# A change to a kernel

A Trainium2 kernel in raw Bass. Each change is traced through the code before it is run; then its result is given, and at the end why.

## The inputs

From the reference program:

~~~python
D_MODEL = 1024
BATCH = 1
SEQ = 128
DEPTH = 1
DEC_BATCH = 1
DEC_SEQ = 512
PAST_LEN = 128
GRID_W = 64
N_HEADS_M = 8
HEAD_DIM_M = 128
D_MLSTM = N_HEADS_M * HEAD_DIM_M
CHUNK = 64
POOL_WINDOWS = (2, 4, 8, 16)
N_POOL_GROUPS = 4
POOL_GROUP_DIM = 128
D_POOL = N_POOL_GROUPS * POOL_GROUP_DIM
N_EXPERT_GROUPS = 4
EXPERTS_PER_GROUP = 4
N_EXPERTS = N_EXPERT_GROUPS * EXPERTS_PER_GROUP
D_EXPERT = 512
TOP_K_IN_GROUP = 2
IN_SPLITS = (D_MLSTM, D_MLSTM, D_MLSTM, D_MLSTM, 4 * N_HEADS_M, D_POOL, D_MODEL, D_MODEL)
D_IN = 4 * D_MLSTM + 4 * N_HEADS_M + D_POOL + 2 * D_MODEL
GATE_OFFSET = 4 * D_MLSTM
EPS = 1e-6
NEG = -1e30
kernel_name = "hybrid_mlstm_pool_hiermoe_diffusion_step"
~~~

The reference program's inputs, by name, type and shape:

~~~text
x_prompt: float32 [1, 128, 1024]
x_sample: float32 [1, 512, 1024]
state_C: float32 [1, 1, 2, 8, 128, 128]
state_n: float32 [1, 1, 2, 8, 128]
state_m: float32 [1, 1, 2, 8]
c: float32 [1, 1024]
c_ctx: float32 [1024]
w_mod: float32 [1, 1024, 6144]
b_mod: float32 [1, 6144]
g_norm1: float32 [1, 1024]
w_in: float32 [1, 1024, 6688]
b_in: float32 [1, 6688]
gn_gain: float32 [1, 1024]
w_pool_grp: float32 [1, 4, 128, 128]
pool_scale: float32 [1, 512]
w_proj_a: float32 [1, 1024, 1024]
w_proj_b: float32 [1, 512, 1024]
w_out: float32 [1, 1024, 1024]
g_norm2: float32 [1, 1024]
w_router_grp: float32 [1, 1024, 4]
b_router_grp: float32 [1, 4]
w_router_exp: float32 [1, 1024, 4, 4]
b_router_exp: float32 [1, 4, 4]
w_exp_gate: float32 [1, 16, 1024, 512]
w_exp_up: float32 [1, 16, 1024, 512]
w_exp_down: float32 [1, 16, 512, 1024]
g_final: float32 [1024]
~~~

## The kernel

This version passes the check below. Parts that the changes do not touch are left out, as marked.

~~~python
import concourse.bass as bass
from concourse import mybir
from contextlib import ExitStack
import numpy as np
F32 = mybir.dt.float32
F32R = mybir.dt.float32r
I32 = mybir.dt.int32
ALU = mybir.AluOpType
ACT = mybir.ActivationFunctionType
AX = mybir.AxisListType.X
P = 128
D = 1024
KT = D // P
TC, TL = 128, 512
T = TC + TL
NT = T // P
NL = TL // P
HALF = T // 2
H = 8
# ... lines 20 to 27 left out
CH = 2048
NRAW = 4
EG, EE = 4, 4
NE = EG * EE
DE = 512
FT = DE // P
SLOTS = 128
# ... lines 35 to 37 left out
ERAW, ESPL = 4, 3
# ... lines 39 to 44 left out
N_O, N_G, N_B, N_A, N_OUT = 4, 8, 2, 4, 4
# ... lines 46 to 50 left out
AT_O = AT_MOD2 + N_MOD2
AT_G = AT_O + N_O
AT_B = AT_G + N_G
AT_A = AT_B + N_B
AT_OUT = AT_A + N_A
C_ID, C_ONE, C_FWD, C_BWD, C_STRICT, C_IOTA, C_NEGF, C_NEGB = (P * i for i in range(8))
# ... lines 57 to 61 left out
C_END = C_EPS + 1
# ... lines 63 to 65 left out
        self.eng, self.sem, self.base, self.n = eng, sem, 0, 0
    def on(self, ins):
        ins.then_inc(self.sem, 1)
        self.n += 1
    def wait(self):
        self.eng.wait_ge(self.sem, self.base + self.n)
    def do(self, ins):
        self.on(ins)
        self.wait()
    def enter(self, base):
        self.base, self.n = base, 0
def layer_kernel(nc, x_d, c_d, wst_d, wg_d, bg_d, col_d, wpool_d, wr_d, br_d, st_d, m0_d, cst_d,
                 rcnt_d, wexp_d, y_d, so_d, mo_d):
    ctx = ExitStack()
    with ctx:
        base = -(-nc.sbuf_base // 32) * 32
        ctx.enter_context(nc.sbuf_tensor("arena", [P, 207 * 256], F32))
        def at(name, kib, shape, dt=F32):
            return nc.alloc_sbuf_tensor_at(name, shape, dt, offset=base + int(kib * 1024))
        def sem(name):
            return ctx.enter_context(nc.semaphore(name))
        cst = at("cst", 0, [P, C_END])
        ident, ones = cst[:, C_ID:C_ID + P], cst[:, C_ONE:C_ONE + P]
        iota = cst[:, C_IOTA:C_IOTA + P]
        eps = cst[:, C_EPS:C_EPS + 1]
        col = at("col", 4.25, [P, W_END])
        mod = at("mod", 4.875, [P, 48, 2])
        gain = at("gain", 5.25, [P, KT, 2])
# ... lines 94 to 108 left out
        wr = at("wr", 7.25, [P, KT, EG + NE])
        br = at("br", 7.875, [P, EG + NE])
        raw = [at(f"raw{s}", 8 + 8 * s, [P, CH]) for s in range(NRAW)]
        whi = [at(f"whi{s}", 40 + 16 * s, [P, CH], F32R) for s in range(2)]
        wlo = [at(f"wlo{s}", 48 + 16 * s, [P, CH], F32R) for s in range(2)]
        hhi = at("hhi", 72, [P, KT, T], F32R)
        hlo = at("hlo", 92, [P, KT, T], F32R)
        hn = at("hn", 112, [P, KT, T])
# ... lines 117 to 121 left out
        TMP = 182.75
# ... lines 123 to 134 left out
        S = at("S", 51, [P, 20 * P])
# ... lines 136 to 146 left out
        TH = at("TH", 132, [P, 2 * KT, T])
# ... lines 148 to 154 left out
        mgh = at("mgh", 112, [P, KT, T], F32R)
        mgl = at("mgl", TMP, [P, KT, T], F32R)
        xres = at("xres", 132, [P, KT, T])
# ... lines 158 to 164 stand in the diff
        selT = at("selT", 61, [P, 2, T], F32R)
        th = at("th", 66, [P, DE])
        act_ = at("act", 68, [P, DE])
        aTh = at("aTh", 70, [P, FT, SLOTS], F32R)
# ... lines 169 to 173 left out
        tkh = at("tkh", 152, [P, NT, D], F32R)
        tkl = at("tkl", 172, [P, NT, D], F32R)
        wtok = at("wtok", 195, [P, NT, NE])
        rank = at("rank", 195.5, [P, NT, NE + 2])
        RT = 196
        lg = at("lg", RT, [P, NT, EG + NE])
        r5 = at("r5", RT + 0.5, [P, 12, NT])
        goh = at("goh", RT + 1, [P, NT, EG])
        les = at("les", RT + 1.125, [P, NT, EE])
        o1 = at("o1", RT + 1.25, [P, NT, EE])
        o2 = at("o2", RT + 1.375, [P, NT, EE])
# ... lines 185 to 192 stand in the diff
            return ps[:, 2 * (e % 4):2 * (e % 4) + 2, 0:HALF]
        def halves(ap):
            return ap.rearrange("p (a n) -> p a n", a=2)
        def f32(t):
            return t.bitcast(F32)
        d_const, d_x, d_st, d_pool, d_wp, d_xr = (sem(n) for n in (
            "d_const", "d_x", "d_st", "d_pool", "d_wp", "d_xr"))
        raw_full = [sem(f"raw_full{s}") for s in range(NRAW)]
        raw_free = [sem(f"raw_free{s}") for s in range(NRAW)]
        hi_ready = sem("hi_ready")
        blk_ready, blk_free = sem("blk_ready"), sem("blk_free")
        s_csil, s_sq, s_ssq, s_rstd, s_hn, s_hhi, s_hlo = (sem(n) for n in (
            "s_csil", "s_sq", "s_ssq", "s_rstd", "s_hn", "s_hhi", "s_hlo"))
        s_wgh, s_wgl, s_gps, s_gate, s_lsg, s_grow, s_gtok = (sem(n) for n in (
            "s_wgh", "s_wgl", "s_gps", "s_gate", "s_lsg", "s_grow", "s_gtok"))
        s_init, s_mrow, s_modT = sem("s_init"), sem("s_mrow"), sem("s_modT")
        s_pick, s_qst, s_kst, s_m, s_kw, s_sc, s_sev, s_tdg, s_exp, s_p, s_pv, s_nm = (
            sem(n) for n in ("s_pick", "s_qst", "s_kst", "s_m", "s_kw", "s_sc", "s_sev", "s_tdg",
                             "s_exp", "s_p", "s_pv", "s_nm"))
        m_free, qc5_free, qc1_free, pv6_free, pv7_free = (sem(n) for n in (
            "m_free", "qc5_free", "qc1_free", "pv6_free", "pv7_free"))
        s_o, s_hd, s_yh, s_yl = (sem(n) for n in ("s_o", "s_hd", "s_yh", "s_yl"))
        s_pool, s_ybh, s_mg, s_mgh, s_mgl, s_xr = (sem(n) for n in (
            "s_pool", "s_ybh", "s_mg", "s_mgh", "s_mgl", "s_xr"))
        s_sq2, s_ssq2, s_rs2, s_h2, s_lg, s_ex, s_am, s_rk, s_tkp, s_tk, s_tkl, s_cnt = (sem(n) for n in (
            "s_sq2", "s_ssq2", "s_rs2", "s_h2", "s_lg", "s_ex", "s_am", "s_rk", "s_tkp", "s_tk",
            "s_tkl", "s_cnt"))
        e_full = [sem(f"e_full{s}") for s in range(ERAW)]
        e_free = [sem(f"e_free{s}") for s in range(ERAW)]
        e_hi, e_mm = sem("e_hi"), sem("e_mm")
        e_th, e_act, e_sel, e_selp, e_selT, e_cmb, e_add, e_gat, e_aTp = (sem(n) for n in (
            "e_th", "e_act", "e_sel", "e_selp", "e_selT", "e_cmb", "e_add", "e_gat", "e_aTp"))
# ... lines 225 to 230 stand in the diff
        v_head, v_item, a_head = sem("dve_head_steps"), sem("dve_item_steps"), sem("act_loop_steps")
        block = ctx.enter_context(nc.Block())
        E_V, E_G8, E_U, E_O, E_Y, E_TH, E_PL, E_B, E_A, E_OUT, E_END = (
            16, 32, 33, 37, 45, 53, 69, 73, 81, 89, 97)
        CV, CU, CO, CTH, CB, CA, COUT = 8, 12, 14, 18, 26, 28, 32
# ... lines 236 to 239 left out
        def _(sp):
# ... lines 241 to 246 left out
            for s in range(NRAW):
                sp.sem_inc(raw_free[s], 1)
            for s in range(ERAW):
                sp.sem_inc(e_free[s], 1)
# ... lines 251 to 254 left out
            sp.wait_ge(blk_ready, E_OUT)
            for s in range(ERAW):
                if s == ERAW - 1:
                    sp.wait_ge(blk_ready, E_END)
                sp.dma_start(eraw[s][:, :], wexp_d[0, s, :, :]).then_inc(e_full[s], 16)
# ... lines 260 to 273 left out
        @block.gpsimd
        def _(gp):
# ... lines 276 to 281 stand in the diff
            def pick_rows(h):
                for d in range(2):
                    row = cst[0:R16, bass.ds(h + (C_ID + d * H), 1)]
                    gp.tensor_tensor(pick[d][:, :], ones[0:R16, :], row.broadcast_to([R16, P]),
# ... lines 286 to 290 left out
            gp.wait_ge(pv7_free, 1 + 3 * H)
# ... lines 292 to 295 left out
            gp.wait_ge(s_nm, H)
            gp.wait_ge(d_pool, 16)
            for g, w in enumerate(WIN):
# ... lines 299 to 339 left out
                st.do(gp.tensor_tensor(CP[1 - src][:, 0:TC], cs, rcnt[:, g, 0:TC], ALU.mult))
                st.do(gp.tensor_tensor(U[:, g, 0:TC], CP[1 - src][:, 0:TC], U[:, g, 0:TC],
                                       ALU.subtract))
            gp.dma_start(wpool[:, :, :], wpool_d).then_inc(d_wp, 16)
# ... lines 344 to 354 stand in the diff
            act.sem_inc(blk_free, 4)
            st = Steps(act, a_steps)
            def split_hi(slot, use, p):
                act.wait_ge(raw_full[slot], (use + 1) * 16)
                act.activation(whi[p][:, :], raw[slot][:, :], ACT.Copy).then_inc(hi_ready, 1)
            def inv_rms(out, in_, n, sem_):
                st.do(act.activation(out, in_, ACT.Ln, bias=eps, scale=1.0 / n))
                act.activation(out, out, ACT.Exp, scale=-0.5).then_inc(sem_, 1)
            act.wait_ge(d_const, 16 * N_SMALL)
            act.activation(csil[:, :, 2:4], cin[:, :, :], ACT.Tanh, scale=0.5).then_inc(s_csil, 1)
            act.activation(wgh[:, :, :], wgr[:, :, :], ACT.Copy).then_inc(s_wgh, 1)
            act.wait_ge(d_x, 16)
            for k in range(KT):
                act.activation(hn[:, k, :], xT[:, k, :], ACT.Square).then_inc(s_sq, 1)
            act.wait_ge(s_ssq, 1)
# ... lines 370 to 380 left out
            act.activation(halves(gI[:, :]), ps[0:R16, 6:8, 0:HALF], ACT.Identity,
                           bias=bg[0:R16, :]).then_inc(s_gate, 1)
            act.activation(halves(gF[:, :]), ps[32:32 + R16, 6:8, 0:HALF], ACT.Identity,
                           bias=bg[32:32 + R16, :]).then_inc(s_gate, 1)
# ... lines 385 to 388 left out
            with act.Fori(0, N_QK // NRAW) as i:
                for j in range(NRAW):
                    split_hi((j + 1) % NRAW, i + AT_QK // NRAW + (j + 1) // NRAW, (j + 1) % 2)
                    for b in range(2):
                        e = 2 * j + b
                        act.wait_ge(blk_ready, i * 8 + e + 1)
                        act.activation(halves(QK[:, i * 8 + e, :]), pair(e), ACT.Identity,
                                       bias=col[:, bass.ds(i * 8 + e + B_IN, 1)])\
# ... lines 397 to 404 left out
            for v in range(H):
# ... lines 406 to 409 left out
                act.activation(halves(vst[v % 2][:, :]), pair(e), ACT.Identity,
                               bias=col[:, 16 + v:17 + v]).then_inc(blk_free, 1)
# ... lines 412 to 427 left out
            for j in range(N_U):
# ... lines 429 to 431 left out
                for b in range(2):
                    e = E_U + 2 * j + b
                    act.wait_ge(blk_ready, e + 1)
                    act.activation(halves(U[:, 2 * j + b, :]), pair(e), ACT.Identity,
                                   bias=col[:, 24 + 2 * j + b:25 + 2 * j + b]).then_inc(blk_free, 1)
            act.wait_ge(s_gtok, 1)
            def scores_weights(i, hp, last=False):
                h, dg, off = i * 2 + hp, DG[hp], OFF[hp]
                def off_exp(d, j, o, t0, n):
                    act.activation(off[d][:, o:o + n], ps[:, 2 + d, t0:t0 + n], ACT.Exp,
                                   bias=a_tok[:, j + 1, bass.ds(h + d * H, 1)])
# ... lines 443 to 460 left out
                for d in range(2):
                    act.activation(kw[hp][d][:, :], ps[:, 4, 2 * P:3 * P], ACT.Copy,
                                   scale=ws_tok[:, bass.ds(h + d * H, 1)]).then_inc(s_kw, 1)
# ... lines 464 to 466 left out
                if not last:
                    act.activation(kst[:, :], QK[:, h + (H + 1), :], ACT.Copy).then_inc(s_kst, 1)
            def final_state(i, hp):
                h = i * 2 + hp
                act.wait_ge(s_pv, h * 6 + 6)
                act.activation(stC[:, :, h, :], ps[:, 7, 0:2 * V1].rearrange(
                    "p (d n) -> p d n", n=V1), ACT.Copy).then_inc(pv7_free, 1)
            def mod_row(i, hp):
                c1 = AT_MOD2 + 2 * hp + 1
                act.wait_ge(raw_free[c1 % NRAW], i + c1 // NRAW + 2)
                act.activation(mrow[:, :], ps[0:4, 0, 0:2 * P], ACT.Copy).then_inc(s_mrow, 1)
            act.activation(kst[:, :], QK[:, H, :], ACT.Copy).then_inc(s_kst, 1)
# ... lines 479 to 486 left out
                mod_row(i + 1, 0)
            i = H // 2 - 1
# ... lines 489 to 497 stand in the diff
                for b in range(2):
                    e, f = E_O + 2 * j + b, 2 * j + b
                    act.wait_ge(blk_ready, e + 1)
                    act.activation(halves(O[:, f, :]), pair(e), ACT.Tanh, scale=0.5,
                                   bias=col[:, 28 + f:29 + f]).then_inc(blk_free, 1)
# ... lines 503 to 506 left out
            with act.Fori(0, N_G // NRAW) as i:
                for j in range(NRAW):
                    c = AT_G + j + 1
                    split_hi(c % NRAW, i + c // NRAW, (j + 1) % 2)
                    for b in range(2):
                        f = 2 * j + b
                        act.wait_ge(blk_ready, i * 8 + E_TH + f + 1)
                        act.activation(halves(TH[:, i * 8 + f, :]), pair(E_TH + f), ACT.Tanh,
                                       scale=0.5, bias=col[:, bass.ds(i * 8 + 36 + f, 1)])\
                           .then_inc(blk_free, 1)
            for g in range(NG):
                act.wait_ge(blk_ready, E_PL + g + 1)
                act.activation(halves(ybh[:, g, :]), pair(E_PL + g), ACT.Copy,
                               scale=col[:, P_S + g:P_S + g + 1]).then_inc(s_ybh, 1)
            split_hi((AT_B + 1) % NRAW, (AT_B + 1) // NRAW, 1)
            for k in range(KT):
                act.activation(hhi[:, k, :], Y[:, k, :], ACT.Copy, scale=half_gn[:, k:k + 1])\
                   .then_inc(s_yh, 1)
# ... lines 525 to 538 stand in the diff
            def expert_hi(c, n=0, used=True):
                act.wait_ge(e_full[c % ERAW], (n * (ECH // ERAW) + c // ERAW + 1) * 16)
                if used:
# ... lines 542 to 561 stand in the diff
                               ps[:, 4 + 2 * a:6 + 2 * a, :], ACT.Copy).then_inc(e_xgh, 1)
            def tanh_gate(x, n):
                act.wait_ge(e_mm, n * ECH + 4 * x + 4)
                act.activation(th[:, :], ps[:, 0, :], ACT.Tanh, scale=0.5).then_inc(e_th, 1)
            def act_hi(x, n):
                act.wait_ge(e_aTp, n * 2 + x + 1)
                act.activation(aTh[:, :, :].rearrange("p f n -> p (f n)"), ps[:, 0, :],
                               ACT.Copy).then_inc(e_aTh, 1)
            def out_hi(x, n):
# ... lines 571 to 573 left out
                act.activation(yh[:, x, :].rearrange("p (a n) -> p a n", a=2), ps[:, 2:4, :],
                               ACT.Copy, scale=wslot[:, x:x + 1]).then_inc(e_yh, 1)
# ... lines 576 to 613 left out
        def _(dve):
            st = Steps(dve, v_steps)
            def split_lo(slot, p, ci):
                dve.wait_ge(hi_ready, ci + 1)
                dve.tensor_tensor(wlo[p][:, :], raw[slot][:, :], f32(whi[p][:, :]), ALU.subtract)\
                   .then_inc(raw_free[slot], 1)
            def by(ap, shape):
                return ap.broadcast_to(shape)
# ... lines 622 to 648 left out
            def modulate(dst, src, k, shift):
                return [dve.tensor_scalar(dst[:, k, a:b], src[:, k, a:b], gain[:, k, c:c + 1],
                                          mod[:, shift + k, c:c + 1], ALU.mult, ALU.add)
                        for c, a, b in ((0, 0, TC), (1, TC, T))]
# ... lines 653 to 720 left out
            def products(i, hp):
                h, dg, off = i * 2 + hp, DG[hp], OFF[hp]
                dve.wait_ge(s_sev, h * 5 + 5)
                for d in range(2):
# ... lines 725 to 728 left out
                    ins = dve.tensor_tensor(diag, diag, S[:, :].rearrange(
# ... lines 730 to 733 left out
                    for j in (range(0, 3), range(1, 4))[d]:
                        o = (OFF_F, OFF_B)[d][j - d]
                        t0, n = ((j + 1) * P, (3 - j) * P) if d == 0 else (0, j * P)
                        ins = dve.tensor_tensor(off[d][:, o:o + n], off[d][:, o:o + n],
# ... lines 738 to 760 left out
            def outputs(i, hp, last=False):
# ... lines 762 to 778 left out
                if not last:
                    dve.tensor_copy(qst[:, :], QK[:, h + 1, TC:T]).then_inc(s_qst, 1)
                assert hs.n == HEAD_STEPS, hs.n
            dve.tensor_copy(qst[:, :], QK[:, 0, TC:T]).then_inc(s_qst, 1)
# ... lines 783 to 791 left out
            i = H // 2 - 1
            exponents(i, 1)
            numerators(i, 0)
            products(i, 1)
# ... lines 796 to 804 stand in the diff
            for t in range(NT):
                hv = Vt[:, t, :, 0:DH]
                st.do(dve.tensor_tensor(tmp, hv, hv, ALU.mult))
                ins = dve.tensor_reduce(hss[:, t, :], tmp, AX, ALU.add)
                if t < NT - 1:
                    st.do(ins)
                else:
                    ins.then_inc(s_hd, 1)
# ... lines 813 to 820 left out
            for k in range(KT):
                e = E_Y + k
                dve.wait_ge(blk_free, 4 + E_Y)
                dve.wait_ge(blk_ready, e + 1)
# ... lines 825 to 832 left out
            for g in range(NG):
                dve.wait_ge(s_ybh, g + 1)
                dve.scalar_tensor_tensor(halves(ybl[:, g, :]), pair(E_PL + g),
                                         col[:, P_S + g:P_S + g + 1], halves(f32(ybh[:, g, :])),
                                         ALU.mult, ALU.subtract).then_inc(blk_free, 1)
            split_lo((AT_B + 1) % NRAW, 1, CB + 1)
            for k in range(KT):
                dve.wait_ge(s_yh, k + 1)
                dve.scalar_tensor_tensor(hlo[:, k, :], Y[:, k, :], half_gn[:, k:k + 1],
                                         f32(hhi[:, k, :]), ALU.mult, ALU.subtract).then_inc(s_yl, 1)
                e = E_B + k
                dve.wait_ge(blk_ready, e + 1)
# ... lines 845 to 851 left out
            for k in range(KT):
                e = E_A + k
                dve.wait_ge(blk_free, 4 + E_B + k + 1)
                dve.wait_ge(blk_ready, e + 1)
                dve.scalar_tensor_tensor(halves(TH[:, KT + k, :]), halves(TH[:, KT + k, :]), 1.0,
                                         pair(e), ALU.add, ALU.mult).then_inc(blk_free, 1)
                dve.wait_ge(blk_free, 4 + e + 1)
                dve.tensor_tensor(TH[:, k, :], TH[:, k, :], TH[:, KT + k, :], ALU.add)\
# ... lines 860 to 870 stand in the diff
                e = E_OUT + k
                dve.wait_ge(blk_ready, e + 1)
                pa, pb = ps[:, 2 * (e % 4), :], ps[:, 2 * (e % 4) + 1, :]
                for j, (c, src, a, b) in enumerate(((0, pa[:, 0:TC], 0, TC),
# ... lines 875 to 879 left out
                dve.sem_inc(blk_free, 1)
                dve.sem_inc(s_xr, 1)
                if k in (0, 2):
                    ci = COUT + 2 + k // 2
                    split_lo((AT_OUT + 2 + k // 2) % NRAW, ci % 2, ci)
            def expert_lo(c, n=0):
                dve.wait_ge(e_hi, n * ECH + c + 1)
                dve.tensor_tensor(elo[c % ESPL][:, :], eraw[c % ERAW][:, :],
                                  f32(ehi[c % ESPL][:, :]), ALU.subtract)\
                   .then_inc(e_free[c % ERAW], 1)
# ... lines 890 to 903 stand in the diff
            def first_max(out, vals, mx):
                st.do(dve.tensor_tensor(t5[:, :, :], vals, over(mx, 4), ALU.is_equal))
                wt = cst[:, C_WT:C_WT + 4 * NT].rearrange("p (t n) -> p t n", n=4)
# ... lines 907 to 914 stand in the diff
            dve.tensor_tensor(t4[:, :, :], gl, over(gm, EG), ALU.subtract).then_inc(s_ex, 1)
            first_max(goh[:, :, :], gl, gm)
            le = lg[:, :, EG:].rearrange("p t (g e) -> p t g e", g=EG)
            st.do(dve.tensor_tensor(t16[:, :, :, :], le, by(goh[:, :, :].unsqueeze(3),
# ... lines 919 to 925 left out
            st.do(dve.tensor_reduce(v2, les[:, :, :], AX, ALU.max))
            dve.tensor_tensor(ed, v2, v1, ALU.subtract).then_inc(s_ex, 1)
            first_max(o2[:, :, :], les[:, :, :], v2)
# ... lines 929 to 938 stand in the diff
            st.do(dve.tensor_scalar(wa, wa, 0.5, None, ALU.mult))
            st.do(dve.tensor_tensor(wb, wa, ed, ALU.mult))
            st.on(dve.tensor_tensor(o1[:, :, :], o1[:, :, :], over(wa, EE), ALU.mult))
            st.do(dve.tensor_tensor(o2[:, :, :], o2[:, :, :], over(wb, EE), ALU.mult))
            st.do(dve.tensor_tensor(o1[:, :, :], o1[:, :, :], o2[:, :, :], ALU.add))
# ... lines 944 to 972 stand in the diff
                          for x in (xgh, xgl))
                dve.tensor_tensor(lo, ps[:, 4 + 2 * a:6 + 2 * a, :], f32(hi), ALU.subtract)\
                   .then_inc(e_xgl, 1)
# ... lines 976 to 991 left out
            def act_lo(x, n):
                dve.wait_ge(e_aTh, n * 2 + x + 1)
                dve.tensor_tensor(aTl[:, :, :].rearrange("p f n -> p (f n)"), ps[:, 0, :],
                                  f32(aTh[:, :, :]).rearrange("p f n -> p (f n)"),
                                  ALU.subtract).then_inc(e_aTl, 1)
            def out_lo(x, n):
                dve.wait_ge(e_yh, n * 2 + 3 + x)
                dve.scalar_tensor_tensor(yl[:, x, :].rearrange("p (a n) -> p a n", a=2),
# ... lines 1000 to 1006 stand in the diff
            rounds = dve.value_load(rounds_i[0:1, 0:1], min_val=1, max_val=ROUNDS)
            with dve.Fori(0, rounds) as r:
# ... lines 1009 to 1042 left out
            for k in range(KT):
                dve.scalar_tensor_tensor(yout[:, k, :], xres[:, k, :], col[:, G_F + k:G_F + k + 1],
                                         rs2[:, :], ALU.mult, ALU.mult).then_inc(s_yo, 1)
        @block.tensor
        def _(pe):
            def mm(out, lhsT, rhs, start, stop):
                return nc.tensor.matmul(out, lhsT, rhs, start=start, stop=stop)
            def three(groups, lh, ll, rh, rl, start, stop):
                for l, r, a, b in ((lh, rh, start, False), (lh, rl, False, False),
                                   (ll, rh, False, stop)):
                    for out, cut in groups:
                        last = mm(out, l, cut(r), a, b)
# ... lines 1055 to 1074 stand in the diff
                    last = mm(out, csil[:, k, 2 - 2 * c2:6 - 2 * c2],
# ... lines 1076 to 1081 stand in the diff
                q = c // 2
# ... lines 1083 to 1094 stand in the diff
                                           ident[0:4, 0:4])
            last.then_inc(s_modT, 1)
            pe.wait_ge(s_wgl, 1)
# ... lines 1098 to 1107 left out
            def v_rows(v, e):
# ... lines 1109 to 1114 left out
                last.then_inc(blk_ready, 1)
# ... lines 1116 to 1164 left out
            def values(i, hp, last=False):
# ... lines 1166 to 1184 left out
                for b in range(2):
                    ins = mm(ps[:, 5, 4 * b:4 * b + 4], mrow[:, b * P:(b + 1) * P], ident[0:4, 0:4],
# ... lines 1187 to 1205 left out
                for d in range(2):
                    ins = mm(ps[:, 7, d * V1:(d + 1) * V1], kw[hp][d][:, :], Vt[:, 0, h, :],
# ... lines 1208 to 1233 left out
            for k in range(H):
# ... lines 1235 to 1241 left out
                last.then_inc(blk_ready, 1)
# ... lines 1243 to 1247 left out
            for g in range(NG):
# ... lines 1249 to 1253 left out
                last.then_inc(blk_ready, 1)
            pe.wait_ge(blk_free, 4 + E_B)
            for j in range(N_B):
                dense(AT_B + j, j % 2, E_B + 4 * j, rh=ybh, rl=ybl, kt=NG)
# ... lines 1258 to 1279 stand in the diff
                for k in range(KT):
# ... lines 1281 to 1296 stand in the diff
                    out = ps[:, 4 + k // 2, (k % 2) * 2 * SLOTS:(k % 2 + 1) * 2 * SLOTS]
                    for t in range(NT):
                        for src in (tkh, tkl):
                            last = mm(out, src[:, t, k * P:(k + 1) * P], sel[:, t, :],
# ... lines 1301 to 1318 left out
            def chunk(c, n):
                pe.wait_ge(e_free[c % ERAW], n * (ECH // ERAW) + c // ERAW + 2)
# ... lines 1321 to 1326 stand in the diff
                        last = three([(ps[:, c // 2, :], lambda w, k=k: w[:, k * DE:(k + 1) * DE])],
                                     xgh[:, kk, x * SLOTS:(x + 1) * SLOTS],
                                     xgl[:, kk, x * SLOTS:(x + 1) * SLOTS], hi, lo,
# ... lines 1330 to 1348 left out
            pe.wait_ge(s_tkl, NT)
            pe.wait_ge(e_sel, 1)
            gather()
            pe.wait_ge(s_cnt, 1)
            rounds = pe.value_load(rounds_i[0:1, 0:1], min_val=1, max_val=ROUNDS)
# ... lines 1354 to 1360 stand in the diff
                        combine(n * KT, k)
                    inner_T(0, n)
# ... lines 1363 to 1378 left out
                    pe.wait_ge(e_sel, n + 2)
# ... lines 1380 to 1383 left out
                    down(1, n)
            pe.wait_ge(e_xgl, rounds * (NPAIR * 2) + 2)
# ... lines 1386 to 1397 stand in the diff
    c[:, C_ID:C_ID + P] = r == q
    c[:, C_ONE:C_ONE + P] = 1
    c[:, C_STRICT:C_STRICT + P] = r < q
# ... lines 1401 to 1416 left out
def _layout(i):
# ... lines 1418 to 1441 left out
    wr = np.concatenate([i["w_router_grp"][0], i["w_router_exp"][0].reshape(D, NE)], 1)
    br = np.concatenate([i["b_router_grp"][0], i["b_router_exp"][0].reshape(NE)])
    st = np.concatenate([i["state_C"][0, 0], i["state_n"][0, 0][..., None]], -1)
# ... lines 1445 to 1450 left out
    cst, rcnt = _constants()
# ... lines 1452 to 1468 left out
    for name, shape in _OUTS:
# ... lines 1470 to 1478 left out
~~~

## The check

Each version is built for the chip and then run in the instruction-level simulator with its race detector on. The run must end, and the outputs must be finite and agree with the reference within bounds. A version can fail by a data race, a semaphore race, a deadlock, NaN or inf, wrong values, a read of memory that it has not written, or a refusal by the build. The simulator fills memory that was never written with NaN and refuses most reads of bytes that still belong to an earlier tile.

## Change 1, to the kernel above

~~~diff
--- before.py
+++ after.py
@@ -158,7 +158,7 @@
         n2 = at("n2", 152, [P, KT, T])
         h2 = at("h2", 112, [P, KT, T])
         rs2 = at("rs2", 192.5, [P, T])
-        eraw = [at(f"eraw{s}", o, [P, CH]) for s, o in enumerate((72, 80, 88, 199))]
+        eraw = [at(f"eraw{s}", o, [P, CH]) for s, o in enumerate((72, 80, 88, 199.25))]
         ehi = [at(f"ehi{s}", 8 + 16 * s, [P, CH], F32R) for s in range(ESPL)]
         elo = [at(f"elo{s}", 16 + 16 * s, [P, CH], F32R) for s in range(ESPL)]
         sel = at("sel", 56, [P, NT, 2 * SLOTS], F32R)
@@ -185,8 +185,10 @@
         t4 = at("t4", RT + 1.5, [P, NT, EE])
         t5 = at("t5", RT + 1.625, [P, NT, EE])
         t16 = at("t16", RT + 1.75, [P, NT, EG, EE])
-        am = at("am", RT + 2.25, [P, NT, NE])
-        thr = at("thr", RT + 2.75, [P, 8])
+        am = at("am", RT + 2.25, [P, NT + 1, NE])
+        thr = at("thr", RT + 2.625, [P, 8])
+        cum = at("cum", RT + 2.65625, [P, NT + 1, NE])
+        lgT = at("lgT", 52, [EG + NE, T])
         yout = at("yout", 152, [P, KT, T])
         ps = ctx.enter_context(nc.psum_tensor("ps", [P, 8, 512], F32))
         def pair(e):
@@ -225,6 +227,8 @@
         e_xgh, e_xgl, e_aTh, e_aTl, e_yh, e_yl = (sem(n) for n in (
             "e_xgh", "e_xgl", "e_aTh", "e_aTl", "e_yh", "e_yl"))
         s_round = sem("s_round")
+        s_hn2, s_sum, s_lgp, s_lgT, s_sumf, s_sum1 = (sem(n) for n in (
+            "s_hn2", "s_sum", "s_lgp", "s_lgT", "s_sumf", "s_sum1"))
         s_sqf, s_ssf, s_rsf, s_out = sem("s_sqf"), sem("s_ssf"), sem("s_rsf"), sem("s_out")
         s_yo, s_sto = sem("s_yo"), sem("s_sto")
         a_steps, v_steps, g_steps = sem("act_steps"), sem("dve_steps"), sem("pool_steps")
@@ -276,6 +280,15 @@
             st = Steps(gp, g_steps)
             gp.memset(gOne[:, :], 1.0).then_inc(s_init, 1)
             gp.memset(Vt[:, :, :, DH:V1], 1.0).then_inc(s_init, 1)
+            def sum_squares(sq, done):
+                gp.wait_ge(done[0], 1)
+                for k in range(1, KT):
+                    gp.wait_ge(done[0], k + 1)
+                    if k > 1:
+                        gp.wait_ge(done[1], k - 1)
+                    gp.tensor_tensor(sq[:, 0, :], sq[:, 0, :], sq[:, k, :], ALU.add)\
+                      .then_inc(done[1], 1)
+            sum_squares(hn, (s_sq, s_sum1))
             gp.wait_ge(s_gtok, 1)
             gp.dma_start(stC[:, :, :, :], st_d).then_inc(d_st, 16)
             gp.wait_ge(blk_ready, E_O)
@@ -344,11 +357,13 @@
             gp.sem_inc(s_pool, 1)
             gp.wait_ge(s_mgl, KT)
             gp.dma_start(xres[:, :, :], x_d).then_inc(d_xr, 16)
+            sum_squares(n2, (s_sq2, s_sum))
             gp.wait_ge(s_rs2, 1)
             for x in range(2):
                 gp.memset(f32(yh[:, x, :]), 0.0).then_inc(e_yh, 1)
                 gp.memset(f32(yl[:, x, :]), 0.0).then_inc(e_yl, 1)
             gp.memset(f32(selT[:, :, :]), 0.0).then_inc(e_selT, 1)
+            sum_squares(h2, (s_sqf, s_sumf))
         @block.scalar
         def _(act):
             act.dma_start(xT[:, :, :], x_d).then_inc(d_x, 16)
@@ -489,9 +504,10 @@
             scores_weights(i, 1, last=True)
             final_state(i, 0)
             mod_row(i, 1)
+            act.wait_ge(s_p, H)
+            split_hi(AT_O % NRAW, AT_O // NRAW, 0)
             final_state(i, 1)
             act.wait_ge(s_nm, H)
-            split_hi(AT_O % NRAW, AT_O // NRAW, 0)
             for j in range(N_O):
                 c = AT_O + j + 1
                 split_hi(c % NRAW, c // NRAW, (j + 1) % 2)
@@ -525,14 +541,18 @@
             done = [E_B + 4, E_B + 8] + [E_A + 2 * j + 2 for j in range(6)]
             for j in range(N_A + N_OUT):
                 c = AT_A + j
-                act.wait_ge(blk_ready, done[j])
-                split_hi(c % NRAW, c // NRAW, j % 2)
-                if 2 <= j < 2 + N_A:
-                    if j == 2:
-                        act.wait_ge(s_yl, KT)
-                    for k in (2 * j - 4, 2 * j - 3):
-                        act.wait_ge(s_mg, k + 1)
-                        act.activation(mgh[:, k, :], TH[:, k, :], ACT.Copy).then_inc(s_mgh, 1)
+                if j == 2:
+                    act.wait_ge(s_yl, KT)
+                ks = range(max(2 * j - 4, 0), 2 * j - 2) if j < 2 + N_A else ()
+                if j < 1 + N_A:
+                    act.wait_ge(blk_ready, done[j])
+                    split_hi(c % NRAW, c // NRAW, j % 2)
+                for k in ks:
+                    act.wait_ge(s_mg, k + 1)
+                    act.activation(mgh[:, k, :], TH[:, k, :], ACT.Copy).then_inc(s_mgh, 1)
+                if j >= 1 + N_A:
+                    act.wait_ge(blk_ready, done[j])
+                    split_hi(c % NRAW, c // NRAW, j % 2)
             for k in range(KT):
                 act.wait_ge(s_xr, k + 1)
                 act.activation(n2[:, k, :], xres[:, k, :], ACT.Square).then_inc(s_sq2, 1)
@@ -542,20 +562,32 @@
                     act.wait_ge(e_mm, n * ECH + c - ESPL + 1)
                 act.activation(ehi[c % ESPL][:, :], eraw[c % ERAW][:, :], ACT.Copy)\
                    .then_inc(e_hi, 1)
-            act.wait_ge(blk_ready, E_END)
-            for c in range(ESPL):
-                expert_hi(c, used=False)
             act.wait_ge(s_ssq2, 1)
             inv_rms(halves(rs2[:, :]), ps[:, 0:2, 0:HALF], D, s_rs2)
+            for k in range(KT):
+                act.wait_ge(s_hn2, k + 1)
+                for c, a, b in ((0, 0, TC), (1, TC, T)):
+                    ins = act.activation(h2[:, k, a:b], h2[:, k, a:b], ACT.Identity,
+                                         bias=mod[:, 24 + k, c:c + 1], scale=gain[:, k, c:c + 1])
+                ins.then_inc(s_h2, 1)
+            act.wait_ge(s_lgp, 1)
+            act.activation(halves(lgT[:, :]), ps[0:EG + NE, 2:4, 0:HALF], ACT.Copy)\
+               .then_inc(s_lgT, 1)
+            def token_hi(t):
+                act.wait_ge(s_tkp, t + 1)
+                act.activation(tkh[:, t, :].rearrange("p (a n) -> p a n", a=2),
+                               ps[:, 4 + 2 * (t % 2):6 + 2 * (t % 2), :], ACT.Copy)\
+                   .then_inc(s_tk, 1)
+            for t in range(2):
+                token_hi(t)
             act.wait_ge(s_ex, 1)
             act.activation(t4[:, :, :], t4[:, :, :], ACT.Exp).then_inc(s_lg, 1)
             act.wait_ge(s_ex, 2)
             act.activation(r5[:, 4, :], r5[:, 4, :], ACT.Exp).then_inc(s_lg, 1)
-            for t in range(NT):
-                act.wait_ge(s_tkp, t + 1)
-                act.activation(tkh[:, t, :].rearrange("p (a n) -> p a n", a=2),
-                               ps[:, 4 + 2 * (t % 2):6 + 2 * (t % 2), :], ACT.Copy)\
-                   .then_inc(s_tk, 1)
+            for t in range(2, NT):
+                token_hi(t)
+            for c in range(ESPL):
+                expert_hi(c, used=False)
             def tokens_hi(a, count):
                 act.wait_ge(e_gat, count)
                 act.activation(xgh[:, 4 * a:4 * a + 4, :].rearrange("p (b k) n -> p b (k n)", b=2),
@@ -796,9 +828,9 @@
             outputs(i, 0)
             dve.wait_ge(s_nm, H - 1)
             numerators(i, 1)
+            split_lo(AT_O % NRAW, 0, CO)
             outputs(i, 1, last=True)
             dve.wait_ge(s_nm, H)
-            split_lo(AT_O % NRAW, 0, CO)
             split_lo((AT_O + 1) % NRAW, 1, CO + 1)
             tmp = Y[:, 0:2, :].rearrange("p a n -> p (a n)")[:, 0:H * DH].rearrange(
                 "p (h n) -> p h n", n=DH)
@@ -860,11 +892,14 @@
                    .then_inc(s_mg, 1)
                 if k % 2 == 1:
                     ci = CA + 2 + k // 2
-                    split_lo((AT_A + 2 + k // 2) % NRAW, ci % 2, ci)
+                    if k < KT - 1:
+                        split_lo((AT_A + 2 + k // 2) % NRAW, ci % 2, ci)
                     for kk in (k - 1, k):
                         dve.wait_ge(s_mgh, kk + 1)
                         dve.tensor_tensor(mgl[:, kk, :], TH[:, kk, :], f32(mgh[:, kk, :]),
                                           ALU.subtract).then_inc(s_mgl, 1)
+                    if k == KT - 1:
+                        split_lo((AT_A + 2 + k // 2) % NRAW, ci % 2, ci)
             dve.wait_ge(d_xr, 16)
             st.wait()
             for k in range(KT):
@@ -890,14 +925,24 @@
             st.do(dve.scalar_tensor_tensor(gain[:, :, :], mod[:, 32:40, :], 1.0,
                                            by(col[:, G_2:G_2 + KT].unsqueeze(2), [P, KT, 2]),
                                            ALU.add, ALU.mult))
-            for c in range(ESPL):
-                expert_lo(c)
+            st.on(dve.memset(am[:, NT, :], 0.0))
+            st.on(dve.memset(cum[:, 0, :], 0.0))
             dve.wait_ge(s_rs2, 1)
             for k in range(KT):
-                st.do(dve.tensor_tensor(h2[:, k, :], xres[:, k, :], rs2[:, :], ALU.mult))
-                ctx_part, lat_part = modulate(h2, h2, k, 24)
-                st.on(ctx_part)
-                lat_part.then_inc(s_h2, 1)
+                dve.tensor_tensor(h2[:, k, :], xres[:, k, :], rs2[:, :], ALU.mult).then_inc(s_hn2, 1)
+            def token_lo(t):
+                dve.wait_ge(s_tk, t + 1)
+                dve.tensor_tensor(tkl[:, t, :].rearrange("p (a n) -> p a n", a=2),
+                                  ps[:, 4 + 2 * (t % 2):6 + 2 * (t % 2), :],
+                                  f32(tkh[:, t, :]).rearrange("p (a n) -> p a n", a=2),
+                                  ALU.subtract).then_inc(s_tkl, 1)
+            def choose(q):
+                at_ = slice(0, 2) if q is None else bass.ds(q * 2 + 2, 2)
+                shape = [P, NT, 2, SLOTS]
+                dve.tensor_tensor(sel[:, :, :].rearrange("p t (x n) -> p t x n", x=2),
+                                  by(iota.unsqueeze(1).unsqueeze(1), shape),
+                                  by(rank[:, :, at_].unsqueeze(3), shape), ALU.is_equal)\
+                   .then_inc(e_sel, 1)
             gm, se, v1, v2, ed, pw, wa, wb = (r5[:, i, :] for i in range(8))
             def over(ap, n):
                 return by(ap.unsqueeze(2), [P, NT, n])
@@ -907,8 +952,10 @@
                 st.do(dve.tensor_tensor(t5[:, :, :], t5[:, :, :], wt, ALU.mult))
                 st.do(dve.tensor_reduce(r5[:, 8, :], t5[:, :, :], AX, ALU.max))
                 st.do(dve.tensor_tensor(out, t5[:, :, :], over(r5[:, 8, :], 4), ALU.is_equal))
+            for t in range(2):
+                token_lo(t)
             dve.wait_ge(s_rk, 1)
-            st.do(dve.tensor_tensor(lg[:, :, :], ps[:, 2, 0:NT * (EG + NE)].rearrange(
+            st.do(dve.tensor_tensor(lg[:, :, :], ps[:, 0, 0:NT * (EG + NE)].rearrange(
                 "p (t n) -> p t n", t=NT), by(br[:, :].unsqueeze(1), [P, NT, EG + NE]), ALU.add))
             gl = lg[:, :, 0:EG]
             st.do(dve.tensor_reduce(gm, gl, AX, ALU.max))
@@ -929,10 +976,14 @@
             st.on(dve.tensor_tensor(t5[:, :, :], o1[:, :, :], o2[:, :, :], ALU.add))
             dve.wait_ge(s_lg, 2)
             st.wait()
-            am4 = am[:, :, :].rearrange("p t (g e) -> p t g e", g=EG)
+            am4 = am[:, 0:NT, :].rearrange("p t (g e) -> p t g e", g=EG)
             gb = by(goh[:, :, :].unsqueeze(3), [P, NT, EG, EE])
             dve.tensor_tensor(am4, by(t5[:, :, :].unsqueeze(2), [P, NT, EG, EE]), gb, ALU.mult)\
                .then_inc(s_am, 1)
+            dve.wait_ge(s_am, 1)
+            for t in range(NT):
+                st.do(dve.tensor_tensor(cum[:, t + 1, :], cum[:, t, :], am[:, t, :], ALU.add))
+            dve.sem_inc(s_am, 1)
             st.do(dve.tensor_reduce(se, t4[:, :, :], AX, ALU.add))
             st.do(dve.scalar_tensor_tensor(pw, ed, 1.0, se, ALU.add, ALU.mult))
             st.do(dve.reciprocal(wa, pw))
@@ -944,29 +995,22 @@
             st.do(dve.tensor_tensor(wtok[:, :, :].rearrange("p t (g e) -> p t g e", g=EG),
                                     by(o1[:, :, :].unsqueeze(2), [P, NT, EG, EE]), gb, ALU.mult))
             dve.wait_ge(s_rk, 2)
-            rk = ps[:, 3, 0:NT * NE].rearrange("p (t n) -> p t n", t=NT)
-            st.do(dve.scalar_tensor_tensor(rank[:, :, 0:NE], rk, 1.0, am[:, :, :], ALU.add, ALU.mult))
+            rk = ps[:, 1, 0:NT * NE].rearrange("p (t n) -> p t n", t=NT)
+            st.do(dve.scalar_tensor_tensor(rank[:, :, 0:NE], rk, 1.0, am[:, 0:NT, :], ALU.add,
+                                            ALU.mult))
             st.do(dve.tensor_scalar(rank[:, :, 0:NE], rank[:, :, 0:NE], -1.0, None, ALU.add))
             st.do(dve.tensor_scalar(rank[:, :, NE:NE + 2], rank[:, :, 0:2], -float(SLOTS), None,
                                     ALU.add))
-            st.do(dve.tensor_reduce(thr[:, 5:6], ps[:, 3, NT * NE:NT * NE + NE], AX, ALU.max))
+            st.do(dve.tensor_reduce(thr[:, 5:6], ps[:, 1, NT * NE:NT * NE + NE], AX, ALU.max))
             st.do(dve.tensor_scalar(thr[:, 0:5], cst[:, C_THR:C_THR + ROUNDS], thr[:, 5:6], None,
                                     ALU.is_lt))
             st.do(dve.tensor_reduce(thr[:, 6:7], thr[:, 0:5], AX, ALU.add))
             dve.tensor_copy(rounds_i[0:1, 0:1], thr[0:1, 6:7]).then_inc(s_cnt, 1)
-            for t in range(NT):
-                dve.wait_ge(s_tk, t + 1)
-                dve.tensor_tensor(tkl[:, t, :].rearrange("p (a n) -> p a n", a=2),
-                                  ps[:, 4 + 2 * (t % 2):6 + 2 * (t % 2), :],
-                                  f32(tkh[:, t, :]).rearrange("p (a n) -> p a n", a=2),
-                                  ALU.subtract).then_inc(s_tkl, 1)
-            def choose(q):
-                at_ = slice(0, 2) if q is None else bass.ds(q * 2 + 2, 2)
-                shape = [P, NT, 2, SLOTS]
-                dve.tensor_tensor(sel[:, :, :].rearrange("p t (x n) -> p t x n", x=2),
-                                  by(iota.unsqueeze(1).unsqueeze(1), shape),
-                                  by(rank[:, :, at_].unsqueeze(3), shape), ALU.is_equal)\
-                   .then_inc(e_sel, 1)
+            choose(None)
+            for t in range(2, NT):
+                token_lo(t)
+            for c in range(ESPL):
+                expert_lo(c)
             def tokens_lo(a, count):
                 dve.wait_ge(e_xgh, count)
                 hi, lo = (x[:, 4 * a:4 * a + 4, :].rearrange("p (b k) n -> p b (k n)", b=2)
@@ -1000,7 +1044,6 @@
                                          ps[:, 2:4, :], wslot[:, x:x + 1],
                                          f32(yh[:, x, :]).rearrange("p (a n) -> p a n", a=2),
                                          ALU.mult, ALU.subtract).then_inc(e_yl, 1)
-            choose(None)
             for a in range(2):
                 tokens_lo(a, a + 1)
             dve.wait_ge(s_cnt, 1)
@@ -1055,20 +1098,23 @@
                 return last
             def cut_half(a):
                 return lambda r: r[:, a * HALF:(a + 1) * HALF]
-            def block_out(e, wh, wl, kt, at_w, rh, rl):
+            def block_out(e, wh, wl, kt, at_w, rh, rl, ready=None):
                 groups = [(pair(e)[:, a, :], cut_half(a)) for a in range(2)]
                 for k in range(kt):
+                    if ready is not None:
+                        pe.wait_ge(ready, k + 1)
                     o = at_w + k * P
                     last = three(groups, wh[:, o:o + P], wl[:, o:o + P], rh[:, k, :], rl[:, k, :],
                                  k == 0, k == kt - 1)
                 return last
             def chunk_split(slot, use):
                 pe.wait_ge(raw_free[slot], use + 2)
-            def dense(c, p, e0, i=0, rh=hhi, rl=hlo, kt=KT, per_i=0, between=None):
+            def dense(c, p, e0, i=0, rh=hhi, rl=hlo, kt=KT, per_i=0, ready=None):
                 chunk_split(c % NRAW, i + c // NRAW)
                 for b in range(CH // (kt * P)):
                     pe.wait_ge(blk_free, i * per_i + e0 + b + 1)
-                    block_out(e0 + b, whi[p], wlo[p], kt, b * kt * P, rh, rl).then_inc(blk_ready, 1)
+                    block_out(e0 + b, whi[p], wlo[p], kt, b * kt * P, rh, rl,
+                              ready if b == 0 else None).then_inc(blk_ready, 1)
             def mod_chunk(slot, use, out, c2):
                 pe.wait_ge(raw_full[slot], (use + 1) * 16)
                 for k in range(KT):
@@ -1076,6 +1122,11 @@
                               raw[slot][:, k * 2 * P:(k + 1) * 2 * P],
                               k == 0 and c2 == 0, k == KT - 1 and c2 == 1)
                 last.then_inc(raw_free[slot], 1)
+            def square_sums(sq, summed, done):
+                pe.wait_ge(summed, KT - 1)
+                for a in range(2):
+                    last = mm(ps[:, a, 0:HALF], ones, sq[:, 0, a * HALF:(a + 1) * HALF], True, True)
+                last.then_inc(done, 1)
             pe.wait_ge(d_const, 16 * N_SMALL)
             pe.wait_ge(s_csil, 4)
             for c in range(N_MOD1):
@@ -1083,12 +1134,7 @@
                 mod_chunk(c % NRAW, c // NRAW, ps[0:4, 2 + q // 2, (q % 2) * 2 * P:
                                                   (q % 2 + 1) * 2 * P], c % 2)
                 if c == N_MOD1 // 2 - 1:
-                    for k in range(KT):
-                        pe.wait_ge(s_sq, k + 1)
-                        for a in range(2):
-                            last = mm(ps[:, a, 0:HALF], ones, hn[:, k, a * HALF:(a + 1) * HALF],
-                                      k == 0, k == KT - 1)
-                    last.then_inc(s_ssq, 1)
+                    square_sums(hn, s_sum1, s_ssq)
             for b in range(8):
                 pe.wait_ge(s_mrow, b // 4 + 1)
                 last = nc.tensor.transpose(ps[:, 4, 4 * b:4 * b + 4], mrow1[:, b * P:(b + 1) * P],
@@ -1258,22 +1304,17 @@
             pe.wait_ge(s_yl, KT)
             for j in range(N_A):
                 dense(AT_A + j, j % 2, E_A + 2 * j)
-            pe.wait_ge(s_mgl, KT)
             for j in range(N_OUT):
-                dense(AT_OUT + j, j % 2, E_OUT + 2 * j, rh=mgh, rl=mgl)
+                dense(AT_OUT + j, j % 2, E_OUT + 2 * j, rh=mgh, rl=mgl,
+                      ready=s_mgl if j == 0 else None)
             pe.wait_ge(blk_free, 4 + E_END)
-            for k in range(KT):
-                pe.wait_ge(s_sq2, k + 1)
+            square_sums(n2, s_sum, s_ssq2)
+            for k in range(KT):
+                pe.wait_ge(s_h2, k + 1)
                 for a in range(2):
-                    last = mm(ps[:, a, 0:HALF], ones, n2[:, k, a * HALF:(a + 1) * HALF],
-                              k == 0, k == KT - 1)
-            last.then_inc(s_ssq2, 1)
-            pe.wait_ge(s_h2, KT)
-            for t in range(NT):
-                for k in range(KT):
-                    last = mm(ps[:, 2, t * (EG + NE):(t + 1) * (EG + NE)],
-                              h2[:, k, t * P:(t + 1) * P], wr[:, k, :], k == 0, k == KT - 1)
-            last.then_inc(s_rk, 1)
+                    last = mm(ps[0:EG + NE, 2 + a, 0:HALF], wr[:, k, :],
+                              h2[:, k, a * HALF:(a + 1) * HALF], k == 0, k == KT - 1)
+            last.then_inc(s_lgp, 1)
             def token_major(t):
                 if t >= 2:
                     pe.wait_ge(s_tkl, t - 1)
@@ -1281,16 +1322,21 @@
                     last = nc.tensor.transpose(ps[:, 4 + 2 * (t % 2) + k // 4, (k % 4) * P:
                                                   (k % 4 + 1) * P], h2[:, k, t * P:(t + 1) * P], ident)
                 last.then_inc(s_tkp, 1)
-            for t in range(2):
+            token_major(0)
+            pe.wait_ge(s_rs2, 1)
+            pe.wait_ge(s_lgT, 1)
+            n = EG + NE
+            for t in range(NT):
+                last = nc.tensor.transpose(ps[:, 0, t * n:(t + 1) * n], lgT[:, t * P:(t + 1) * P],
+                                           ident[0:n, 0:n])
+            last.then_inc(s_rk, 1)
+            for t in range(1, 4):
                 token_major(t)
-            pe.wait_ge(s_am, 1)
-            for t in range(NT + 1):
-                out = ps[:, 3, t * NE:(t + 1) * NE]
-                for u in range(min(t + 1, NT)):
-                    last = mm(out, ones if u < t else cst[:, C_STRICT:C_STRICT + P], am[:, u, :],
-                              u == 0, u == min(t, NT - 1))
-            last.then_inc(s_rk, 1)
-            for t in range(2, NT):
+            pe.wait_ge(s_am, 2)
+            out = ps[:, 1, 0:(NT + 1) * NE].rearrange("p (t n) -> p t n", n=NE)
+            mm(out, cst[:, C_STRICT:C_STRICT + P], am[:, :, :], True, False)
+            mm(out, ones, cum[:, :, :], False, True).then_inc(s_rk, 1)
+            for t in range(4, NT):
                 token_major(t)
             def gather():
                 for k in range(KT):
@@ -1321,6 +1367,8 @@
                 return ehi[c % ESPL], elo[c % ESPL]
             def gate_up(x, n):
                 for c in range(4):
+                    if x == 0 and c < 2:
+                        pe.wait_ge(e_xgl, n * 2 + c + 1)
                     hi, lo = chunk(4 * x + c, n)
                     for k in range(4):
                         kk = (c % 2) * 4 + k
@@ -1354,7 +1402,6 @@
             with pe.Fori(0, rounds) as r:
                 with pe.Fori(0, NPAIR) as q:
                     n = r * NPAIR + q
-                    pe.wait_ge(e_xgl, n * 2 + 2)
                     gate_up(0, n)
                     outputs_split(n)
                     for k in range(4):
@@ -1386,12 +1433,7 @@
             outputs_split(rounds * NPAIR)
             for k in range(KT):
                 combine(rounds * (NPAIR * KT), k)
-            for k in range(KT):
-                pe.wait_ge(s_sqf, k + 1)
-                for a in range(2):
-                    last = mm(ps[:, a, 0:HALF], ones, h2[:, k, a * HALF:(a + 1) * HALF],
-                              k == 0, k == KT - 1)
-            last.then_inc(s_ssf, 1)
+            square_sums(h2, s_sumf, s_ssf)
 def _constants():
     c = np.zeros((P, C_END), np.float32)
     r, q = np.arange(P)[:, None], np.arange(P)[None, :]
~~~

### Trace

1. Hunks in order.
- Line 158: `eraw[3]` moves from 199 to 199.25 KiB.
- Line 185: `am` gains a row, `thr` moves, `cum` and `lgT` are new.
- Line 225: six semaphores.
- Pool: `sum_squares` on `hn`, `n2`, `h2`.
- ACT: `split_hi(AT_O)` earlier, after `s_p`; `mgh` 6 and 7 before the split at j=5; modulation, `lgT` and `token_hi` added; `expert_hi` later.
- DVE: `split_lo(AT_O)` earlier; `mgl` before the last split; `s_hn2`, `cum`, `token_lo`, `choose(None)` and `expert_lo` reordered.
- PE: per-k `s_mgl` waits, `square_sums`, transposed router (banks 2, 3, then 0), two-matmul rank (bank 1), per-half `e_xgl` waits.

2. Space, in bytes.
- `am` is 6*16*4 = 384 B, so RT+2.25 ends at RT+2.625, where `thr` starts; its 32 B end at 2.65625. `cum` adds 384 B and ends at RT+3.03125 = 199.03125, below 199.25.
- `eraw[3]` is 204032+8192 = 212224. The arena is 207*1024 = 211968, so the tile runs 256 B past it. The Trainium skill's SBUF page gives about 208 KiB usable (212992), which leaves 768 B less `base`. `at` uses `alloc_sbuf_tensor_at`, which takes an offset and not the arena. The value of `nc.sbuf_base` is not printed, nor is any tile above 207. A small risk stays open.

3. `lgT` at 52 to 54.5 KiB lies on `wlo[0]` (48–56), `S`, and `elo[2]` (48–56).
- Is `wlo[0]` still read when ACT writes? ACT waits `s_lgp`, which PE raises after every dense block. The DVE write of `wlo[0]` reached PE through `raw_free`.
- Can `elo[2]` overwrite `lgT` too early? `expert_lo` now follows `dve.wait_ge(s_rk, 1)`, raised by the last transpose of `lgT`. Ordered.

4. Pool sums. For k=1 the wait is done[0]≥2; for k=2 done[0]≥3 and done[1]≥1; for k=7 done[0]≥8 and done[1]≥6. PE waits `KT - 1` = 7, so the last add has landed. Row 0 is changed in place with a wait between adds. Operands are SBUF fp32, legal on Pool. For `hn`, ACT supplies `s_sq`, and the Pool stream has only two memsets ahead, so PE's wait on `s_sum1` has no cycle. For `n2`, Pool runs the sum before `wait_ge(s_rs2, 1)`, and `s_rs2` depends on the sum, in the right direction. For `h2`, `s_sqf` comes from ACT lines that are left out; the old PE loop waited on the same counts for the same rows.

5. `square_sums` writes banks 0 and 1 with `True, True`, one matmul per bank. Before it, `blk_free` 4+E_END = 101 covers the last evacuation. The final one replaces a loop that waited on `s_sqf` with a later wait. Closed.

6. Early `split_hi(AT_O)`. Its `whi[0]` is 40–48; the DVE partner writes `wlo[0]`, 48–56, over `S` at 51.
- `S` is read by `products`; `act.wait_ge(s_p, H)` and DVE order place both writes after head 7's products, apart from pipeline overlap: `numerators(i, 1)` stands between, and it needs values made from those products.
- Can it deadlock? ACT waits `s_p` and `raw_full`; `mod_row(i, 1)` has already waited for head 7's mod chunk. DVE blocks on hi_ready CO+1 = 15 before `outputs(i, 1)`. Nothing printed makes ACT need `outputs(i, 1)` before the split. `final_state(i, 1)` follows it, and needs `s_pv` only.
- What else sits in 40–51 during attention is left out.

7. Merge loop. j=2 gives k 0,1; j=3 2,3; j=4 4,5; j=5 `range(6, 8)`; all eight appear once. At j=5 ACT copies first, then waits done[5] = E_A+8 and splits. DVE at k=7 raises `s_mg`, makes `mgl` 6,7, then `split_lo` with ci = 33, which waits hi_ready 34: the sixth split after CA=28. Counts agree. The `s_yl` wait precedes split j=2 only, and the B loop on DVE needs splits j=0,1 at most.

8. OUT block 0 waits `s_mgl` k+1 per k; `mgl` k follows `mgh` k, so both operands are ready. Block b=1 comes after all eight.

9. Modulation on ACT. DVE waits out `gain` by `st.do`, then raises `s_hn2` per k. ACT's two Identity writes cover 0:128 and 128:640; the second carries `s_h2`, and the Trainium skill's tensor page calls ACT strict FIFO. Scale and bias are [P,1] pointers, legal. PE waits `s_h2` k+1 up to 8 before transposing `h2`. `h2` lies over `mgh`, whose readers ended by E_END: DVE's last OUT wait is blk_ready 97. The same wait covers the memsets of `am` and `cum` inside the old `mgl` range 182.75–202.75.

10. Router. `wr[:, k, :]` is [128,20], `h2` [128,320], output 20 partitions in banks 2 and 3, accumulated over k. ACT copies all 20x640 to `lgT`. PE waits `s_rs2` before writing bank 0, since ACT's Ln reads banks 0,1, and `s_lgT` for the data. `ident[0:20, 0:20]` matches. Five transposes fill columns 0:100, the same layout DVE reads.

11. Rank. Strict times `am` gives earlier rows of the same tile; ones times `cum[t]` gives earlier tiles. For t=0 `cum` is the memset zero; for t=5 `am[NT]` is zero and `cum[5]` the total. Old values match. Both memsets were counted by `st.on`, so later `st.do` waits include them. `dve.sem_inc(s_am, 1)` is a sequencer increment, but the last `st.do` waited for completion; PE waits 2. The first matmul starts all 96 columns and the second adds. Bank 1 was last read by ACT before `s_rs2`, and DVE reads it after `s_rk` 2.

12. Token pipeline, a cycle?
- PE 0, router transpose, then 1, 2 (`s_tkl` 1), 3 (`s_tkl` 2), rank, 4 (`s_tkl` 3).
- ACT 0,1, exps, 2,3,4; DVE 0,1, router, `s_rk` 2, `choose`, 2,3,4.
- ACT's `s_ex` waits come after 0,1, which DVE needs before it reaches `s_rk` 1. PE's rank needs `s_am` 2, which needs ACT's exps. Token 4 needs DVE's token 2, which needs `s_rk` 2, already issued. No cycle.
- `tkh` covers `n2`; ACT waited `s_ssq2` after PE's read.

13. Expert setup and loop. The removed blk_ready wait is covered by `s_ssq2`, since PE raised it after all dense blocks; so `ehi` may overwrite `raw` and `whi[0]`. In `gate_up(0)`, c=0 reads kk 0–3 after `e_xgl` n*2+1 and c=1 reads 4–7 after n*2+2, matching `tokens_lo` halves. Banks 0,1 there are free after `s_cnt`, raised after DVE's reads of bank 1. `choose(None)` writes `sel` (56–61) once `rank` is final; gather waits `e_sel`.

14. Weighing. No fault follows from the printed lines. The riskiest new access is `lgT` on `elo[2]`, closed by `dve.wait_ge(s_rk, 1)`. Open remain the 256 B beyond the arena and the unseen tiles under `whi[0]` and `wlo[0]` at the early `AT_O` split. A pass is forecast.

Verdict before the run: it passes the check (chance of passing: 80 in 100).

### Result

The version passed the check.

## Why change 1 passed

A near version failed with a data race:

~~~text
RaceCondition: Single-core race (core 0)
WRITE(lgT_174) without proper synchronization with prior op READ(h2_136) which is PE instruction #4155, but this WRITE is only synchronized with PE instructions through #4147.
Prior Instruction I-6666 :  PE Matmult out=[dt.float32@ps_set+2944:[[4096, 128], [1, 128]]] in=[dt.float32@cst_49_set:[[1052, 128], [1, 128]], dt.float32@h2_136_set+4480:[[5120, 128], [1, 128]]] start_tensor_calc=True stop_tensor_calc=True is_transpose=True tile_size=(128, 128) tile_position=(0, 0)  update:S[s_tkp]++1
[cut]
~~~

From that version to this one:

~~~diff
--- before.py
+++ after.py
@@ -189,5 +189,5 @@
         thr = at("thr", RT + 2.625, [P, 8])
         cum = at("cum", RT + 2.65625, [P, NT + 1, NE])
-        lgT = at("lgT", 128.5, [EG + NE, T])
+        lgT = at("lgT", 52, [EG + NE, T])
         yout = at("yout", 152, [P, KT, T])
         ps = ctx.enter_context(nc.psum_tensor("ps", [P, 8, 512], F32))
@@ -1331,5 +1331,5 @@
                                            ident[0:n, 0:n])
             last.then_inc(s_rk, 1)
-            for t in range(1, NT):
+            for t in range(1, 4):
                 token_major(t)
             pe.wait_ge(s_am, 2)
@@ -1337,4 +1337,6 @@
             mm(out, cst[:, C_STRICT:C_STRICT + P], am[:, :, :], True, False)
             mm(out, ones, cum[:, :, :], False, True).then_inc(s_rk, 1)
+            for t in range(4, NT):
+                token_major(t)
             def gather():
                 for k in range(KT):
~~~

`lgT` is the riskiest new buffer. ACT writes it after only `act.wait_ge(s_lgp, 1)`, and PE raises `s_lgp` before `token_major(0)`, so its address must avoid any data already in place that later PE work still reads.

At 128.5 KiB it fell inside `h2` (112 to 132 KiB). The offset of 16.5 KiB is element 4224, and the tile ends at element 4864, across rows k=6 and k=7. Row 7 starts at 4480, the offset in the message. The pair is named: PE #4155 is the k=7 transpose of `token_major(0)`, eight instructions after #4147, through which the `lgT` write was ordered. Its output, `ps` element 2944, is bank 5 column 384, as k=7 and t=0 give.

At 52 KiB the tile (52 to 54.5) lies on `wlo[0]`, read before `s_lgp`, and on `elo[2]`, written only after `dve.wait_ge(s_rk, 1)`; the last transpose of `lgT` raises `s_rk`.

The second hunk matters as well: `for t in range(1, NT)` before the rank matmuls would stop at token 4, which waits `s_tkl` 3. DVE's `token_lo(2)` follows `dve.wait_ge(s_rk, 2)`, raised only after that loop. The message shown reports only the race, so that deadlock is read from the code alone. `range(1, 4)` breaks the cycle.

Message and code decide the race; code decides the cycle.

On a chip. No chip run of this version is shown, and a pass in the simulator leaves that open.

The trace in hindsight. The forecast was right. Steps 3 and 12 decided it: step 3 placed `lgT` on `wlo[0]` and `elo[2]` and found both orders, and step 12 found that token 4 needs `s_rk` 2 "already issued". Those are the two places where the near version differs. The pass settles, for the simulator, the 256 bytes of `eraw[3]` beyond the arena and the early `AT_O` split. Step 6 rested on left-out lines for the inside of `numerators` and the tiles at 40 to 51 KiB; step 4 did so for the ACT lines that raise `s_sqf`, and step 7 for the DVE lines of the B loop.

To carry over. When a new scratch tile is laid over an existing one at a fixed address, list each read of the old tile issued after the semaphore its writer waits on. When a loop is moved ahead of a semaphore increment, check that none of its waits needs that increment.
